# Attention probability·value product: softmax denominators from a ones column in V, with new V layouts in DRAM and SBUF

A Trainium2 kernel in Tile, reviewed for correctness before it was run.

## The reference

~~~python
import jax, jax.numpy as jnp
from jax import lax
import numpy as np
D_MODEL = 1024
BATCH = 1
SEQ = 2048
DEPTH = 1
PLE_DIM = 256
MIX_WIDTH = D_MODEL
HEAD_DIM = 64
ATT_WIDTH = MIX_WIDTH // 2
N_ATT_HEADS = ATT_WIDTH // HEAD_DIM
SG_WIDTH = MIX_WIDTH - ATT_WIDTH
N_SG_GROUPS = 8
SG_GROUP_DIM = SG_WIDTH // N_SG_GROUPS
CHUNK = 128
Q_BLOCK = 128
D_FF = 4 * D_MODEL
IN_PROJ_WIDTH = 3 * ATT_WIDTH + N_ATT_HEADS + 2 * SG_WIDTH
EPS = 1e-6
kernel_name = "hybrid_fox_gmlp_sandwich_ple"
def rms_norm(x, g):
    xf = x.astype(jnp.float32)
    y = xf * lax.rsqrt(jnp.mean(xf * xf, axis=-1, keepdims=True) + EPS)
    return (y * g.astype(jnp.float32)).astype(x.dtype)
def layer_norm(x, g, b):
    xf = x.astype(jnp.float32)
    mu = jnp.mean(xf, axis=-1, keepdims=True)
    xc = xf - mu
    y = xc * lax.rsqrt(jnp.mean(xc * xc, axis=-1, keepdims=True) + EPS)
    return (y * g.astype(jnp.float32) + b.astype(jnp.float32)).astype(x.dtype)
def forgetting_attention(q, k, v, f_logit):
    B, S, H, Dh = q.shape
    nb = S // Q_BLOCK
    log_f = jax.nn.log_sigmoid(f_logit.astype(jnp.float32))
    c = jnp.transpose(jnp.cumsum(log_f, axis=1), (0, 2, 1))
    qh = jnp.transpose(q, (0, 2, 1, 3)).astype(jnp.float32) * (Dh ** -0.5)
    kh = jnp.transpose(k, (0, 2, 1, 3)).astype(jnp.float32)
    vh = jnp.transpose(v, (0, 2, 1, 3)).astype(jnp.float32)
    q_blocks = jnp.transpose(qh.reshape(B, H, nb, Q_BLOCK, Dh), (2, 0, 1, 3, 4))
    cq_blocks = jnp.transpose(c.reshape(B, H, nb, Q_BLOCK), (2, 0, 1, 3))
    k_pos = jnp.arange(S)
    def one_block(args):
        qb, cqb, bi = args
        q_pos = bi * Q_BLOCK + jnp.arange(Q_BLOCK)
        logits = (jnp.einsum('bhqd,bhkd->bhqk', qb, kh)
                  + cqb[..., :, None] - c[..., None, :])
        causal = k_pos[None, :] <= q_pos[:, None]
        logits = jnp.where(causal, logits, -jnp.inf)
        probs = jax.nn.softmax(logits, axis=-1)
        return jnp.einsum('bhqk,bhkd->bhqd', probs, vh)
    out = lax.map(one_block, (q_blocks, cq_blocks, jnp.arange(nb)))
    out = jnp.transpose(out, (1, 0, 3, 2, 4)).reshape(B, S, H * Dh)
    return out.astype(q.dtype)
def chunked_spatial_gating(u, v, ln_g, ln_b, w_s, b_s):
    B, S, _ = u.shape
    nc = S // CHUNK
    u = jax.nn.gelu(u)
    v = layer_norm(jax.nn.gelu(v), ln_g, ln_b)
    vc = v.reshape(B, nc, CHUNK, N_SG_GROUPS, SG_GROUP_DIM)
    mask = jnp.tril(jnp.ones((CHUNK, CHUNK), dtype=w_s.dtype))
    w = w_s * mask[None]
    mixed = (jnp.einsum('gts,bcsgd->bctgd', w, vc)
             + jnp.transpose(b_s)[None, None, :, :, None])
    return u * mixed.reshape(B, S, SG_WIDTH)
def setup_inputs(seed: int = 0) -> dict:
    key = jax.random.key(seed)
    ks = jax.random.split(key, 24)
    n = jax.random.normal
    f32 = jnp.float32
    def gain(k, shape):
        return 1.0 + 0.05 * n(k, shape, f32)
    x = n(ks[0], (BATCH, SEQ, D_MODEL), f32)
    p = n(ks[1], (DEPTH, BATCH, SEQ, PLE_DIM), f32)
    w_in = n(ks[2], (DEPTH, D_MODEL, IN_PROJ_WIDTH), f32) * D_MODEL ** -0.5
    f_bias = (jnp.linspace(1.0, 5.0, N_ATT_HEADS, dtype=f32)[None, :]
              + 0.1 * n(ks[3], (DEPTH, N_ATT_HEADS), f32))
    sg_ln_g = gain(ks[4], (DEPTH, SG_WIDTH))
    sg_ln_b = 0.02 * n(ks[5], (DEPTH, SG_WIDTH), f32)
    sg_w = n(ks[6], (DEPTH, N_SG_GROUPS, CHUNK, CHUNK), f32) * CHUNK ** -0.5
    sg_b = 1.0 + 0.02 * n(ks[7], (DEPTH, N_SG_GROUPS, CHUNK), f32)
    att_out_g = gain(ks[8], (DEPTH, ATT_WIDTH))
    sg_out_g = gain(ks[9], (DEPTH, SG_WIDTH))
    w_out = n(ks[10], (DEPTH, MIX_WIDTH, D_MODEL), f32) * MIX_WIDTH ** -0.5
    pre_mix_g = gain(ks[11], (DEPTH, D_MODEL))
    post_mix_g = gain(ks[12], (DEPTH, D_MODEL))
    pre_ffn_g = gain(ks[13], (DEPTH, D_MODEL))
    post_ffn_g = gain(ks[14], (DEPTH, D_MODEL))
    w_ff1 = n(ks[15], (DEPTH, D_MODEL, D_FF), f32) * D_MODEL ** -0.5
    w_ff2 = n(ks[16], (DEPTH, D_FF, D_MODEL), f32) * D_FF ** -0.5
    ple_w = n(ks[17], (DEPTH, PLE_DIM, D_MODEL), f32) * PLE_DIM ** -0.5
    ple_gate_w = n(ks[18], (DEPTH, D_MODEL, D_MODEL), f32) * D_MODEL ** -0.5
    ple_gate_b = 0.02 * n(ks[19], (DEPTH, D_MODEL), f32)
    return {"x": x, "p": p, "w_in": w_in, "f_bias": f_bias,
            "sg_ln_g": sg_ln_g, "sg_ln_b": sg_ln_b, "sg_w": sg_w, "sg_b": sg_b,
            "att_out_g": att_out_g, "sg_out_g": sg_out_g, "w_out": w_out,
            "pre_mix_g": pre_mix_g, "post_mix_g": post_mix_g,
            "pre_ffn_g": pre_ffn_g, "post_ffn_g": post_ffn_g,
            "w_ff1": w_ff1, "w_ff2": w_ff2,
            "ple_w": ple_w, "ple_gate_w": ple_gate_w, "ple_gate_b": ple_gate_b}
def reference(x, p, w_in, f_bias, sg_ln_g, sg_ln_b, sg_w, sg_b, att_out_g, sg_out_g,
              w_out, pre_mix_g, post_mix_g, pre_ffn_g, post_ffn_g, w_ff1, w_ff2,
              ple_w, ple_gate_w, ple_gate_b):
    B, S, _ = x.shape
    splits = [ATT_WIDTH, 2 * ATT_WIDTH, 3 * ATT_WIDTH,
              3 * ATT_WIDTH + N_ATT_HEADS, 3 * ATT_WIDTH + N_ATT_HEADS + SG_WIDTH]
    h = x
    for i in range(DEPTH):
        a = rms_norm(h, pre_mix_g[i])
        z = a @ w_in[i]
        q, k, v, f, u_sg, v_sg = jnp.split(z, splits, axis=-1)
        q = q.reshape(B, S, N_ATT_HEADS, HEAD_DIM)
        k = k.reshape(B, S, N_ATT_HEADS, HEAD_DIM)
        v = v.reshape(B, S, N_ATT_HEADS, HEAD_DIM)
        y_att = forgetting_attention(q, k, v, f + f_bias[i])
        y_sg = chunked_spatial_gating(u_sg, v_sg, sg_ln_g[i], sg_ln_b[i],
                                      sg_w[i], sg_b[i])
        y = jnp.concatenate([rms_norm(y_att, att_out_g[i]),
                             rms_norm(y_sg, sg_out_g[i])], axis=-1)
        h = h + rms_norm(y @ w_out[i], post_mix_g[i])
        c = rms_norm(h, pre_ffn_g[i])
        ff = jnp.square(jax.nn.relu(c @ w_ff1[i])) @ w_ff2[i]
        h = h + rms_norm(ff, post_ffn_g[i])
        gate = jax.nn.sigmoid(h @ ple_gate_w[i] + ple_gate_b[i])
        h = h + gate * (p[i] @ ple_w[i])
    return h
_drawn_inputs = setup_inputs
def setup_inputs(seed=0):
    import zlib
    import numpy as np
    out = dict(_drawn_inputs(seed))
    spreads = {}
    factors = {'sg_ln_g': 25.573, 'sg_ln_b': 59.997, 'sg_b': 45.445, 'ple_gate_b': 29.08}
    for name, (base, spread) in spreads.items():
        noise = np.random.default_rng([zlib.crc32(name.encode()), seed]).standard_normal(out[name].shape)
        drawn = base * np.exp(spread * noise) if base else spread * noise
        out[name] = __import__('jax').numpy.asarray(drawn.astype(out[name].dtype))
    for name, factor in factors.items():
        out[name] = (out[name] * factor).astype(out[name].dtype)
    return out
~~~

## The kernel before

This version passed the check below.

Parts that the change does not touch are left out, as marked.

~~~python
from collections import deque
from contextlib import ExitStack
import concourse.bass as bass
import concourse.tile as tile
from concourse import mybir
from concourse.masks import make_identity
from concourse._compat import with_exitstack
F32 = mybir.dt.float32
F32R = mybir.dt.float32r
AF = mybir.ActivationFunctionType
ALU = mybir.AluOpType
AX = mybir.AxisListType
PSUM = bass.MemoryType.PSUM
DRAM = bass.MemoryType.DRAM
P = 128
S = 2048
D = 1024
H = 8
HD = 64
AW = 512
FF = 4096
PLE = 256
NT = S // P
TB = 512
NB = S // TB
KC = D // P
EPS = 1e-6
NEG = -1e30
@with_exitstack
def trunk(ctx, tc, x, p, w_in, f_bias, sg_ln_g, sg_ln_b, sg_w, sg_b, att_out_g, sg_out_g,
# ... lines 31 to 33 left out
    def pool(stack, name, bufs=1, space=None, side="left"):
        kw = {} if space is None else {"space": space}
        return stack.enter_context(tc.tile_pool(name=name, bufs=bufs, side=side, reuse_waits="tile", **kw))
    sc, ve, po, pe, sy = nc.scalar, nc.vector, nc.gpsimd, nc.tensor, nc.sync
    x, p, out = x[0], p[0, 0], out[0]
    w_in, w_out, w_ff1, w_ff2 = w_in[0], w_out[0], w_ff1[0], w_ff2[0]
    ple_w, ple_gate_w = ple_w[0], ple_gate_w[0]
    dram = ctx.enter_context(tc.tile_pool(name="dram", bufs=1, space=DRAM))
    qS = dram.tile([NB, H, P + 2, TB], F32, name="qS")
    kS = dram.tile([NB, H, P + 2, TB], F32, name="kS")
    vS = dram.tile([NB, H, P, 4, P], F32, name="vS")
    ysS = dram.tile([NT, P, 4, 2, P], F32, name="ysS")
    attS = dram.tile([S, AW], F32, name="attS")
    hS = dram.tile([S, D], F32, name="hS")
    yS = dram.tile([S, D], F32, name="yS")
    cS = dram.tile([KC, P, S], F32, name="cS")
    jS = dram.tile([7, 3, P, 2, 512], F32, name="jS")
    hidC = dram.tile([2, 16, 8, P, 512], F32, name="hidC")
    const = ctx.enter_context(tc.tile_pool(name="const", bufs=1))
    ident = const.tile([P, P], F32, name="ident")
    make_identity(nc, ident)
    mhalf = const.tile([P, 8], F32, name="mhalf")
    ve.memset(mhalf, -0.5)
    hr_all = const.tile([P, NT], F32, name="hr_all")
    mix_stack = ExitStack()
    const1 = mix_stack.enter_context(tc.tile_pool(name="const1", bufs=1))
    widep = mix_stack.enter_context(tc.tile_pool(name="widep", bufs=1))
    c_all = const1.tile([P, NT, H], F32, name="c_all")
    c0_all = const1.tile([P, NB, H], F32, name="c0_all")
    dmask_r = const1.tile([P, P], F32R, name="dmask")
    dmask = dmask_r.bitcast(F32)
    ve.memset(dmask, 0.0)
    po.affine_select(out=dmask_r, in_=dmask, pattern=[[-1, P]], compare_op=ALU.is_ge, fill=NEG,
                     base=0, channel_multiplier=1)
    ident_r = const1.tile([P, P], F32R, name="ident_r")
    ve.tensor_copy(ident_r, ident)
    def bcast(pool, name, v, n):
        t = pool.tile([P, n], F32, name=name)
        sy.dma_start(t, v[0].partition_broadcast(P))
        return t
    def per_part(pool, name, v, n):
        t = pool.tile([P, n], F32, name=name)
        sy.dma_start(t, v[0].rearrange("(k p) -> p k", p=P))
        return t
    def split(dst, src, hi="pool", lo="dve"):
        if hi == "pool":
            po.tensor_scalar(dst[:, 0], src, 1.0, 0.0, ALU.mult, ALU.add)
        elif hi == "act":
            sc.copy(dst[:, 0], src)
        else:
            ve.tensor_copy(dst[:, 0], src)
        e = {"dve": ve, "pool": po}[lo]
        e.tensor_tensor(dst[:, 1], src, dst[:, 0].bitcast(F32), ALU.subtract)
    def mm3(ps, l, r, first, last):
        pe.matmul(ps, l[0], r[0], start=first, stop=False)
        pe.matmul(ps, l[0], r[1], start=False, stop=False)
        pe.matmul(ps, l[1], r[0], start=False, stop=last)
    def rstd_of(pool, ss, n, width, name="rstd"):
        r = pool.tile([P, n], F32, name=name)
        ve.tensor_scalar(r, ss, 1.0 / width, EPS, ALU.mult, ALU.add)
        po.tensor_tensor(r, r, mhalf[:, :n], ALU.pow)
        return r
    def evac_split(dst, ps, scale, lo_out=None):
        sc.activation(dst[:, 0], ps, AF.Copy, scale=scale)
        ve.scalar_tensor_tensor(dst[:, 1], ps, scale, dst[:, 0].bitcast(F32), ALU.mult, ALU.subtract)
    mph = ExitStack()
    pmph = ExitStack()
    mst = pool(mph, "mst", side="right")
    msm = pool(mph, "msm", 2, side="right")
    pM = pool(pmph, "pM", 2, PSUM)
    more_m = []
    turn_m = 0
    def place_m():
# ... lines 107 to 109 left out
        return p.tile([P, 512], F32, name="pM" if p is pM else "pM3")
    NKM = 2
    KM = [mst.tile([P, TB], F32R, name=f"KM{e}") for e in range(NKM)]
    QM = [mst.tile([P, TB], F32R, name=f"QM{e}") for e in range(2)]
    for t in KM + QM:
        ve.memset(t.bitcast(F32), 0.0)
    for t in QM:
        ve.memset(t[HD:HD + 2].bitcast(F32), 1.0)
    def maxima(b):
        def rows(h, mh):
            ps = place_m()
            pe.transpose(ps[:8, :P], mh.rearrange("p a b -> p (a b)").bitcast(F32), ident)
            mr = msm.tile([8, P], F32, name="mr", bufs=1)
            sc.copy(mr, ps[:8, :P])
            for l in range(2):
                sy.dma_start(qS[b, h, P + l].rearrange("(t i) -> t i", i=P), mr[4 * l:4 * l + 4])
        last = None
        ps = place_m()
        pe.matmul(ps[:, :H], ident[:, 0:1].broadcast_to([P, P]), c_all[:, 4 * b], start=True, stop=True)
        ve.tensor_copy(c0_all[:, b], ps[:, :H])
        n = 0
        for h in range(H):
            q = QM[h % 2]
            sc.dma_start(q[:HD].bitcast(F32), qS[b, h, :HD])
            mx = msm.tile([P, 4, 6], F32, name="mx")
            po.memset(mx, NEG)
            for c in range(b + 1):
                km = KM[n % NKM]
                n += 1
                sc.dma_start(km[:HD + 2].bitcast(F32), kS[c, h, HD:])
                for tt in range(4):
                    w = TB if c < b else P * (tt + 1)
                    ps = place_m()
                    pe.matmul(ps[:, :w], q[:, tt * P:(tt + 1) * P], km[:, :w], start=True, stop=True)
                    full = w if c < b else w - P
                    if full:
                        ve.tensor_reduce(mx[:, tt, c:c + 1], ps[:, :full], AX.X, ALU.max)
                    if c == b:
                        dg = ps[:, w - P:w]
                        ve.tensor_tensor_reduce(out=dg, in0=dg, in1=dmask, scale=1.0, scalar=NEG,
                                                op0=ALU.add, op1=ALU.max, accum_out=mx[:, tt, 5:6])
                    yield
            if last is not None:
                rows(*last)
            m = msm.tile([P, 4], F32, name="m")
            ve.tensor_reduce(m, mx, AX.X, ALU.max)
            ve.tensor_scalar(m, m, -1.0, c0_all[:, b, h:h + 1], ALU.mult, ALU.subtract)
            mh = msm.tile([P, 2, 4], F32R, name="mh")
            ve.tensor_copy(mh[:, 0], m)
            ve.tensor_tensor(mh[:, 1], m, mh[:, 0].bitcast(F32), ALU.subtract)
            last = (h, mh)
            yield
# ... lines 162 to 165 left out
    def put_v(b, tt, ps, st):
        evac_split(st, ps, 1.0)
        for hl in range(2):
            sy.dma_start(vS[b, :, :, tt, hl * HD:(hl + 1) * HD].rearrange("h p d -> p h d"),
                         st[:, hl].bitcast(F32).rearrange("p (h d) -> p h d", d=HD))
    class Filler:
        def __init__(self, gen, parts, ticks):
            self.gen, self.rate, self.due, self.left = gen, parts / max(1, ticks), 0.0, parts
        def tick(self):
            self.due += self.rate
            while self.due >= 1.0 and self.left:
                self.due -= 1.0
                self.left -= 1
# ... lines 179 to 182 left out
    wide = [widep.tile([P, 2, 512], F32R, name=f"wide{e}") for e in range(16)]
    with ExitStack() as ph:
        cst = pool(ph, "cst1", 1)
        stg = pool(ph, "stg", 2)
        small = pool(ph, "small1", 2)
        wrp = pool(ph, "wrp", 3)
        wsp = pool(ph, "wsp", 12)
# ... lines 190 to 195 left out
        WARM, LO_DVE, SGW = 12, (4, 6, 7), 4
        MT, LN0, PLAN, XN = 22, 8, (11, 14, 18), (11, 12, 13, 14)
        g_pre = cst.tile([P, KC], F32, name="g_pre")
        g_sgo = cst.tile([P, 4], F32, name="g_sgo")
        fb = cst.tile([P, H], F32, name="fb")
        lng = cst.tile([P, AW], F32, name="lng")
        lnb = cst.tile([P, AW], F32, name="lnb")
        sgb = cst.tile([P, H], F32, name="sgb")
        ones = cst.tile([P, P], F32, name="ones")
        upper = cst.tile([P, P], F32, name="upper")
        sgwT = cst.tile([P, H, 2, P], F32R, name="sgwT")
        csum = cst.tile([P, NB + 1, H], F32, name="csum")
        def prep_consts():
# ... lines 209 to 214 left out
            ve.memset(ones, 1.0)
            po.affine_select(out=upper, in_=ones, pattern=[[1, P]], compare_op=ALU.is_ge, fill=0.0,
                             base=0, channel_multiplier=-1)
        def prep_sgw():
            wn = xin.tile([P, D], F32, name="xt").rearrange("p (g s) -> p g s", s=P)
            sy.dma_start(wn, sg_w[0].rearrange("g t s -> t g s"))
            po.affine_select(out=wn, in_=wn, pattern=[[0, H], [-1, P]], compare_op=ALU.is_ge, fill=0.0,
                             base=0, channel_multiplier=1)
            for g0 in (0, 4):
                ps = ptp.tile([P, 4, P], F32, name="tp")
                for g in range(4):
                    pe.transpose(ps[:, g], wn[:, g0 + g], ident)
                sc.copy(sgwT[:, g0:g0 + 4, 0], ps)
                ve.tensor_tensor(sgwT[:, g0:g0 + 4, 1], ps, sgwT[:, g0:g0 + 4, 0].bitcast(F32), ALU.subtract)
        def x_load(b, tts=range(4), st=None):
            st = st or {"xs": [], "ss": small.tile([P, 4, 2], F32, name="xss")}
            for tt in tts:
                xt = xin.tile([P, D], F32, name="xt")
# ... lines 233 to 236 left out
        def x_norm(st, parts, rest=None):
            ss = st["ss"]
            for t0, t1 in parts:
                for tt in range(t0, t1):
                    for hf in range(2):
# ... lines 242 to 246 left out
                        junk = sg1.tile([P, 512], F32, name="junk")
# ... lines 248 to 254 left out
        def x_turn(st, b, kc, aT):
            ps = ptp.tile([P, 4, P], F32, name="tp")
# ... lines 257 to 261 left out
        def x_turn_tile(st, tt, aT):
            for k4 in range(0, KC, 4):
                ps = ptp.tile([P, 4, P], F32, name="tp")
# ... lines 265 to 268 left out
        def wgroup(c0, width, places=None, raws=()):
            ts = []
            for kc in range(KC):
                raw = raws[kc] if kc < len(raws) else wrp.tile([P, 512], F32, name="wraw")
                sy.dma_start(raw[:, :width], w_in[kc * P:(kc + 1) * P, c0:c0 + width])
                t = places[kc] if places else wsp.tile([P, 2, 512], F32R, name="wsp")
# ... lines 275 to 278 left out
        GROUPS = ((2224, 344), (1880, 344), (1536, 344), (0, 512), (512, 512), (1024, 512))
        def block(b, aT, hooks, fill, first=None):
            ug, gv, wt = first or (sg1.tile([P, 4, AW], F32, name="ug"), sg1.tile([P, 4, AW], F32, name="gv"), None)
            s1 = small.tile([P, 4, 2], F32, name="s1")
            ss = small.tile([P, 4], F32, name="lnss")
            mu = small.tile([P, 4], F32, name="mu")
            zf = small.tile([P, 4, H], F32, name="zf")
            vn = sg1.tile([P, 2, 4, AW], F32R, name="vn")
            e = small.tile([P, 4, H], F32, name="lse")
            s_ = small.tile([P, 4, H], F32, name="lss")
            s2 = small.tile([P, 4, H], F32, name="lss2")
            pl = small.tile([P, 4, H], F32, name="lpl")
            car = small.tile([P, 5, H], F32, name="car")
            yss = small.tile([P, 4], F32, name="yss")
# ... lines 293 to 295 left out
            def uv_done(tt, ps):
# ... lines 297 to 301 left out
                junk = sg1.tile([P, 512], F32, name="junk")
# ... lines 303 to 306 left out
            def qk_done(dst, scale):
                def done(pr, ps):
                    st = stg.tile([P, 2, TB], F32R, name="stg")
# ... lines 310 to 316 left out
            def v_done(tt, ps):
                put_v(b, tt, ps, stg.tile([P, 2, TB], F32R, name="stg"))
# ... lines 319 to 337 left out
            def run_sum():
                ps = pmx.tile([P, 512], F32, name="pmx")
# ... lines 340 to 342 left out
            def turn_sum():
                ps = pmx.tile([P, 512], F32, name="pmx")
                for tt in range(4):
                    pe.transpose(ps[:H, tt * P:(tt + 1) * P], c_all[:, 4 * b + tt], ident)
                cT = small.tile([H, 2, TB], F32R, name="cT", bufs=1)
# ... lines 348 to 358 left out
            def mix(g2):
                ps = pmx.tile([P, 512], F32, name="pmx")
# ... lines 361 to 366 left out
            def y_norm():
                for tt in range(4):
                    junk = sg1.tile([P, 512], F32, name="junk")
# ... lines 370 to 373 left out
            def y_turn(fc):
                ps = ptp.tile([P, 4, P], F32, name="tp")
                for tt in range(4):
                    pe.transpose(ps[:, tt], ys[:, tt, fc * P:(fc + 1) * P], ident)
                st = stg.tile([P, 2, TB], F32R, name="stg")
# ... lines 379 to 400 left out
            for gi, (c0, width) in enumerate(GROUPS):
                if gi == 5 and b == NB - 1:
                    break
                for n in range(4):
                    ps = pacc.tile([P, 512], F32, name="pacc")
# ... lines 406 to 418 left out
                    for f in hooks.get(i, ()):
                        f()
                    if n == 3 and gi + 1 < len(GROUPS):
                        wt = wgroup(*GROUPS[gi + 1], wide[:KC] if gi == 4 and b == NB - 1 else None)
        NX0 = 2
        st = x_load(0, range(NX0))
        sy.dma_start(g_pre, pre_mix_g[0].rearrange("(k p) -> p k", p=P))
        ug0 = sg1.tile([P, 4, AW], F32, name="ug")
        gv0 = sg1.tile([P, 4, AW], F32, name="gv")
        warm = ptp.tile([P, 4, P], F32, name="tp")
        for n in range(WARM):
            pe.matmul(warm.rearrange("p a b -> p (a b)"), KM[0][:, :P], KM[0], start=True, stop=True)
        aT = wide[:KC]
        for tt in range(NX0):
# ... lines 433 to 437 left out
        prep_consts()
        for b in range(NB):
            hooks = {i: [] for i in range(24)}
            if b == 0:
                for i in range(2):
                    hooks[i] += [lambda i=i: x_norm(st, ((2 + i, 3 + i),)), lambda i=i: x_turn_tile(st, 2 + i, wide)]
                hooks[SGW].append(prep_sgw)
            fill = Filler(maxima(b - 1), m_units(b - 1), (23 if b < NB - 1 else MT) * KC) if b else Filler(iter(()), 0, 1)
            nxt = []
            if b + 1 < NB:
                box = {}
                hooks[7].append(lambda: box.update(x_load(b + 1)))
# ... lines 450 to 453 left out
            block(b, aT, hooks, fill, None if b else (ug0, gv0, wt0))
            if b < NB - 1:
                fill.drain()
            aT = nxt
    more_m.clear()
    ph = ExitStack()
    aph = ExitStack()
    cst = pool(ph, "cst2")
    yp = pool(ph, "yp")
    wsm = pool(ph, "wsm", 2)
    pT = pool(ph, "pT", 1, PSUM)
    pW = pool(ph, "pW", 1, PSUM)
    acs = pool(aph, "acs", side="right")
    acv = pool(aph, "acv", side="right")
    small = pool(aph, "small2", 2, side="right")
    pp = pool(aph, "pp", 5, side="right")
    accp = pool(aph, "accp", 2, side="right")
    pS = pool(aph, "pS", 2, PSUM, side="right")
    pO = pool(aph, "pO", 2, PSUM, side="right")
    g_att = cst.tile([P, AW], F32, name="g_att")
    g_post = cst.tile([P, D], F32, name="g_post")
    KCOLS = 2 * S
    NQ = 3
    KA = acs.tile([P, KCOLS], F32R, name="KA")
    KS = acs.tile([P, KCOLS], F32R, name="KS")
    V = acv.tile([P, KCOLS // P, P], F32R, name="V")
    QB = [acs.tile([P, TB], F32R, name=f"QB{e}") for e in range(NQ)]
    QS = [acs.tile([P, TB], F32R, name=f"QS{e}") for e in range(NQ)]
    w_o = [wide[2 * kc:2 * kc + 2] for kc in range(KC)]
    def pad_q(e):
        ve.memset(QB[e][HD:].bitcast(F32), 0.0)
    def pad_k(c):
        cs = slice(c * TB, (c + 1) * TB)
        (ve if c < PADV else po).memset(KA[HD:, cs].bitcast(F32), 1.0)
    PADV = 1
    for c in range(NQ):
        pad_q(c)
    for c in range(KCOLS // TB):
        pad_k(c)
    wo_raw = {}
    DQA = 1
    def load_wo(n):
        kc, hs = n // 2, slice(n % 2 * 512, (n % 2 + 1) * 512)
        wo_raw[n] = yp.tile([P, 512], F32, name="xt2", bufs=2)
        sy.dma_start(wo_raw[n], w_out[kc * P:(kc + 1) * P, hs])
    def wo_hi(n):
        sc.copy(w_o[n // 2][n % 2][:, 0], wo_raw[n])
    def wo_lo(n):
        w = w_o[n // 2][n % 2]
        ve.tensor_tensor(w[:, 1], wo_raw.pop(n), w[:, 0].bitcast(F32), ALU.subtract)
    blk = {}
    def bias_of(b):
# ... lines 506 to 508 left out
        bias = small.tile([P, NT, H], F32, name="bias", bufs=2)
        ve.scalar_tensor_tensor(bias[:, :n], c_all[:, :n], -1.0,
                                c0_all[:, b].unsqueeze(1).broadcast_to([P, n, H]), ALU.mult, ALU.add)
        blk[b] = bias
        return blk[b]
    heads = [(b, h) for h in range(H) for b in range(2)] + [(b, h) for b in range(2, NB) for h in range(H)]
    def slot(k):
        b, h = heads[k]
        n = TB * (b + 1)
        return h % 4 * 2 * TB if b < 2 else KCOLS - n if b == 2 and h % 2 else (h % (KCOLS // n)) * n
    def qset(k):
        return k % NQ
    def dq(k):
        return sc if k < DQA else sy
    def load_kv(k):
        b, h = heads[k]
        bs = slice(int(b == 1), b + 1)
        k0, k1 = slot(k) + bs.start * TB, slot(k) + (b + 1) * TB
        def places(t):
            return t[:, k0:k1].bitcast(F32).rearrange("p (n t) -> p n t", t=TB)
        dq(k).dma_start(places(KS), kS[bs, h, :P].rearrange("n p t -> p n t"))
        dq(k).dma_start(places(KA)[:HD], kS[bs, h, HD:P].rearrange("n p t -> p n t"))
        dq(k).dma_start(V[:, k0 // P:k1 // P].bitcast(F32).rearrange("p (n t) d -> p n t d", t=4),
                     vS[bs, h].rearrange("n p t d -> p n t d"))
    def load_q(k):
        b, h = heads[k]
        e = qset(k)
        dq(k).dma_start(QS[e][:HD].bitcast(F32), qS[b, h, :HD])
        dq(k).dma_start(QS[e][HD:].bitcast(F32), qS[b, h, :HD])
        dq(k).dma_start(QB[e][:HD + 2].bitcast(F32), qS[b, h, HD:])
    accs, outs = {}, {}
    HI_DVE = ((), (), (1,), (1, 4, 7, 10))
    SUM_DVE = ((), (), (), (2, 5, 8, 11))
    HL_POOL = ((1,), (), (), ())
    def scores(k, j):
        b, h = heads[k]
        k0 = slot(k)
        e = qset(k)
        off = max(0, j - 4 * b) * P
        js = slice(k0 + j * P, k0 + (j + 1) * P)
        ps = pS.tile([P, 512], F32, name="pS")
        pe.matmul(ps[:, off:], KS[:, js], QS[e][:, off:], start=True, stop=False)
        diag = j >= 4 * b
        by_pe = diag and b < MASKB
        pe.matmul(ps[:, off:], KA[:, js], QB[e][:, off:], start=False, stop=not by_pe)
        if by_pe:
            pe.matmul(ps[:, off:off + P], dmask_r, ident_r, start=False, stop=True)
        if j == 0:
            accs[k] = accp.tile([P, TB], F32, name="acc")
        acc = accs[k]
        pr = acc if j == 0 else pp.tile([P, TB], F32, name="pr")
        sc.activation(pr[:, off:], ps[:, off:], AF.Exp, bias=bias_of(b)[:, j, h:h + 1])
        if diag and not by_pe:
            po.affine_select(out=pr[:, off:off + P], in_=pr[:, off:off + P], pattern=[[1, P]],
                             compare_op=ALU.is_ge, fill=0.0, base=0, channel_multiplier=-1)
        hl = pp.tile([P, 2, TB], F32R, name="hl")
        on_pool = j % 12 in HL_POOL[b]
        if on_pool:
            po.tensor_scalar(hl[:, 0, off:], pr[:, off:], 1.0, 0.0, ALU.mult, ALU.add)
        elif j % 12 in HI_DVE[b]:
            ve.tensor_copy(hl[:, 0, off:], pr[:, off:])
        else:
            sc.copy(hl[:, 0, off:], pr[:, off:])
        (po if on_pool else ve).tensor_tensor(hl[:, 1, off:], pr[:, off:], hl[:, 0, off:].bitcast(F32), ALU.subtract)
        if j:
            (ve if on_pool or j % 12 in SUM_DVE[b] else po).tensor_tensor(acc[:, off:], acc[:, off:], pr[:, off:], ALU.add)
        return hl
    def weigh(k, j, hl):
        b, h = heads[k]
        nj = 4 * (b + 1)
        off = max(0, j - 4 * b) * P
        if j == 0:
            outs[k] = pO.tile([P, 512], F32, name="pO")
        o = outs[k]
        vj = V[:, slot(k) // P + j]
        pe.matmul(o[:, off:], vj, hl[:, 0, off:], start=j == 0, stop=False)
        pe.matmul(o[:, off:], vj, hl[:, 1, off:], start=False, stop=j == nj - 1)
    def finish(k):
        b, h = heads[k]
        os = accp.tile([P, TB], F32, name="os", bufs=1)
        sc.copy(os, outs.pop(k))
        acc = accs.pop(k)
        yield
        lt = pT.tile([P, 4, P], F32, name="pT")
        for tt in range(4):
            pe.transpose(lt[:, tt], acc[:, tt * P:(tt + 1) * P], ident)
        l = small.tile([P, 4], F32, name="l")
        ve.tensor_reduce(l, lt, AX.X, ALU.add)
        ve.reciprocal(l, l)
        yield
        yt = pT.tile([P, 4, P], F32, name="pT")
        for tt in range(4):
            pe.transpose(yt[:, tt], os[:, tt * P:(tt + 1) * P], ident)
        lo = small.tile([P, 4, HD], F32, name="ylo", bufs=1)
        sc.copy(lo, yt[:, :, HD:])
        ve.tensor_tensor(lo, yt[:, :, :HD], lo, ALU.add)
        yo = small.tile([P, 4, HD], F32, name="yo")
        if k == len(heads) - 1:
            ve.tensor_tensor(tail_yn[0][:, AW - HD:], lo[:, 0], l[:, 0:1].broadcast_to([P, HD]), ALU.mult)
        ve.tensor_tensor(yo, lo, l.unsqueeze(2).broadcast_to([P, 4, HD]), ALU.mult)
        sy.dma_start(attS[b * TB:(b + 1) * TB, h * HD:(h + 1) * HD].rearrange("(a p) d -> p a d", p=P), yo)
        yield
    def project(b):
        def load(tt, width=AW):
            r0 = b * TB + tt * P
            yn = yp.tile([P, AW], F32, name="yn", bufs=2)
            sy.dma_start(yn[:, :width], attS[r0:r0 + P, :width])
            return yn
        def square(yn):
            ss = wsm.tile([P, 1], F32, name="ass")
            junk = yp.tile([P, AW], F32, name="yjunk")
            sc.activation(junk, yn, AF.Square, accum_out=ss)
            return rstd_of(wsm, ss, 1, AW, "ar")
        def normal(yn, r):
            ve.scalar_tensor_tensor(yn, yn, r, g_att, ALU.mult, ALU.mult)
        def load_ys(tt):
            t = yp.tile([P, 4, 2, P], F32R, name="ysT")
            sy.dma_start(t.bitcast(F32), ysS[4 * b + tt])
            return t
        last = b == NB - 1
        ys_t = load_ys(0)
        yn = load(0, AW - HD if last else AW)
        if last:
            tail_yn.append(yn)
        yield
        if not last:
            yield
        r_yn = square(yn)
        yield
        normal(yn, r_yn)
        yield
        if not last:
            yield
        nb = 2 * last
        rest = deque()
        def tail(r0, zs, xs, ss2):
            hss = wsm.tile([P, 2], F32, name="hss")
            r = wsm.tile([P, 1], F32, name="zr")
            def scale():
                ve.tensor_tensor(ss2[:, 0:1], ss2[:, 0:1], ss2[:, 1:2], ALU.add)
                ve.tensor_scalar(r, ss2[:, 0:1], 1.0 / D, EPS, ALU.mult, ALU.add)
                po.tensor_tensor(r, r, mhalf[:, :1], ALU.pow)
            def normed(hf):
                ve.scalar_tensor_tensor(zs[hf], zs[hf], r, g_post[:, hf * 512:(hf + 1) * 512], ALU.mult, ALU.mult)
            def added(hf):
                ve.tensor_tensor(zs[hf], zs[hf], xs[hf], ALU.add)
                sy.dma_start(hS[r0:r0 + P, hf * 512:(hf + 1) * 512], zs[hf])
                junk = yp.tile([P, AW], F32, name="yjunk")
                sc.activation(junk, zs[hf], AF.Square, accum_out=hss[:, hf:hf + 1])
            def of_h():
                ve.tensor_tensor(hss[:, 0:1], hss[:, 0:1], hss[:, 1:2], ALU.add)
                hr = hr_all[:, r0 // P:r0 // P + 1]
                ve.tensor_scalar(hr, hss[:, 0:1], 1.0 / D, EPS, ALU.mult, ALU.add)
                po.tensor_tensor(hr, hr, mhalf[:, :1], ALU.pow)
            rest.extend((scale, *[lambda: None] * GAP, lambda: normed(0), lambda: added(0),
                         lambda: normed(1), lambda: added(1), of_h))
        for tt in range(4):
            r0 = b * TB + tt * P
            ps = pT.tile([P, 4, P], F32, name="pT")
            for fc in range(4):
                pe.transpose(ps[:, fc], yn[:, fc * P:(fc + 1) * P], ident)
            if tt < 3:
                yn = load(tt + 1)
            ya_t = yp.tile([P, 2, 4, P], F32R, name="yaT", bufs=2)
# ... lines 673 to 675 left out
            ss2 = wsm.tile([P, 2], F32, name="zss")
            zs, xs, pss = [None] * 2, [], []
            if last and tt == 0:
                parts = ((0, (4, 5, 6, 7)), (1, (4, 5, 6, 7)), (0, (3, 2, 0, 1)), (1, (3, 2, 0, 1)))
            else:
                parts = ((0, (4, 5, 6, 7, 3, 2, 0, 1)), (1, (4, 5, 6, 7, 3, 2, 0, 1)))
            n = 0
            for hf, kcs in parts:
                if kcs[0] == 4:
                    nm = "pM" if pm_free and nb % 3 else "pW"
                    pss.append((pM if nm == "pM" else pW).tile([P, 512], F32, name=nm))
                    nb += 1
                for kc in kcs:
# ... lines 689 to 691 left out
                    if n in (6, 7):
                        xs.append(yp.tile([P, 512], F32, name="xt2", bufs=2))
                        sy.dma_start(xs[-1], x[r0:r0 + P, (n - 6) * 512:(n - 5) * 512])
                    if tt < 3:
                        if n == YSQ:
                            r_yn = square(yn)
                        if n == YNO:
                            normal(yn, r_yn)
                        if hf == 1 and kc == 7:
                            ys_t = load_ys(tt + 1)
                    if kc == 1:
                        zs[hf] = yp.tile([P, 512], F32, name="z2", bufs=2)
                        sc.copy(zs[hf], pss[hf])
                        junk = yp.tile([P, AW], F32, name="yjunk")
                        sc.activation(junk, zs[hf], AF.Square, accum_out=ss2[:, hf:hf + 1])
# ... lines 707 to 709 left out
        while rest:
            rest.popleft()()
            if not last:
                yield
    YSQ, YNO = 8, 13
    MASKB = 4
    PREPT = 54
    GAP = 2
    FIN = (0, 2, 4)
    LA = 4
    NPROJ = 5 + 4 * 17 + 6
    tail_yn = []
    P2PARTS = 105
    LVSTEPS = 54
# ... lines 724 to 726 left out
    hls = {}
    late = None
    pm_free = False
    kv_next = q_next = 0
    def fetch(k):
        nonlocal kv_next, q_next
        while q_next < len(heads) and q_next <= k + NQ - 1:
            load_q(q_next)
            if q_next < 2:
# ... lines 736 to 738 left out
        while kv_next < len(heads):
            b = heads[kv_next][0]
            if kv_next > (k + 6 if b < 2 else k + 1) and not (kv_next == 2 * H and k >= 2 * H - 4):
                break
            load_kv(kv_next)
            kv_next += 1
    class Spread:
        def __init__(self, *gens):
            self.gens, self.due = list(gens), 0.0
        def tick(self, rate):
            self.due += rate
            while self.due >= 1.0 and self.gens:
                if next(self.gens[0], "end") == "end":
                    self.gens.pop(0)
                else:
                    self.due -= 1.0
        def drain(self):
            while self.gens:
                for _ in self.gens.pop(0):
                    pass
    def late_v():
        for tt in range(4):
            ps = pW.tile([P, 512], F32, name="pW")
# ... lines 762 to 766 left out
            put_v(NB - 1, tt, ps, pp.tile([P, 2, TB], F32R, name="hl"))
            yield
            yield
    lv = Spread(late_v())
    mx3 = Spread(fill.gen, maxima(NB - 1))
    proj = Spread()
    n3 = m_units(NB - 1)
    m01 = (M3PART * n3 + fill.left) / MEND
    rates = {0: (m01, 0), 1: (m01, 0), 2: ((1 - M3PART) * n3 / 94, P2PARTS / 96),
             3: (0, (3 * NPROJ - P2PARTS) / 120)}
    ahead = 0
    WOS = 12
    WO0, WOH, WOL = 56, 2, 4
    WO = {i: n for i, n in zip([WO0 + n * WOS // 4 for n in range(16)], (8, 9, 10, 11, 12, 13, 14, 15, 6, 7, 4, 5, 0, 1, 2, 3))}
    fetch(0)
    for i, (k, j) in enumerate(steps):
        b, h = heads[k]
        if j == 0 and k:
            fetch(k)
        if b == 3 and not pm_free:
            mx3.drain()
            pm_free = True
        mx3.tick(rates[b][0] if i < MEND or b > 1 else 0)
        if b < 2:
            lv.tick(40 / LVSTEPS)
        while ahead < len(steps) and ahead <= i + LA:
            hls[steps[ahead]] = scores(*steps[ahead])
            ahead += 1
# ... lines 795 to 797 left out
        for d, f in ((0, load_wo), (WOH, wo_hi), (WOL, wo_lo)):
            if i - d in WO:
                f(WO[i - d])
        weigh(k, j, hls.pop((k, j)))
        if late is not None and (j in (0, 1, 3) if b == 0 else j in FIN):
            bb, hh = heads[late[0]]
            if next(late[1], "end") == "end":
                late = None
                if hh == H - 1:
                    proj.gens.append(project(bb))
        if j == nstep[k] - 1:
            if late is not None:
                bb, hh = heads[late[0]]
                for _ in late[1]:
                    pass
                if hh == H - 1:
                    proj.gens.append(project(bb))
            late = (k, finish(k))
            if k == len(heads) - 1:
                proj.drain()
                last_proj = project(NB - 1)
                next(last_proj)
        proj.tick(rates[b][1])
    for _ in late[1]:
        pass
    aph.close()
    mph.close()
    TF = 1024
    FCH = 256
    TMP = 3
    NF = FF // FCH
    KH = KC // 2
    NBF = S // TF
    ft = ctx.enter_context(ExitStack())
    fr = ExitStack()
    fps = ctx.enter_context(ExitStack())
    fsm = pool(ft, "fsm", side="right")
    small = pool(ft, "small3", 2, side="right")
    tmp = pool(ft, "tmp", TMP, side="right")
    ctx3 = pool(ft, "ctx3", side="right")
    cta = pool(fr, "cta", side="right")
    w1s = ExitStack()
    w1q = pool(w1s, "w1q", side="right")
    pf1 = pool(fps, "pf1", 3, PSUM, side="right")
    g_pf = per_part(fsm, "g_pf", pre_ffn_g, KC)
    v_t = fsm.tile([P, 512], F32, name="v")
    x_t = fsm.tile([P, 512], F32, name="x")
    ng_pf = fsm.tile([P, KC], F32, name="ng_pf")
    ve.tensor_scalar(ng_pf, g_pf, -1.0, None, ALU.mult)
    ws = [fsm.tile([P, 4, P], F32, name=f"ws{e}") for e in range(2)]
    px = [w1q.tile([P, 4, P], F32, name=f"px{e}") for e in range(3)]
    def w1_places(pl):
        all = pl.tile([P, 3, KC, P], F32, name="w1raw")
        return all, [all[:, e] for e in range(3)]
    def w1_pieces(pl):
        return [pl.tile([P, 2, 4, P], F32R, name=f"w1p{e}") for e in range(3)]
    _, w1raw = w1_places(w1q)
    LATE = (6, 3, 7, 2, 4)
    B = [[None] * KH for _ in range(8)]
    early = [ctx3.tile([P, 2, 512], F32R, name=f"B{m}_2") for m in (1, 3, 2)]
    kept = [ctx3.tile([P, 2, 512], F32R, name=f"B{m}_1") for m in LATE]
    for k in range(2):
        for m in range(1, 8):
            B[m][k] = kept[LATE.index(m)] if k and m in LATE else cta.tile([P, 2, 512], F32R, name=f"B{m}_{k}")
    for m, t in zip((1, 3, 2), early):
        B[m][2] = t
    Bn = [row[:] for row in B]
    def halves_of(dst, src, hi, lo):
        if hi == "act":
            sc.copy(dst[:, 0], src)
# ... lines 868 to 872 left out
    def new_ps():
        nonlocal nps
        nps += 1
        if pf2 is None or nps % 8 < 3:
            return pf1.tile([P, 512], F32, name="pf1")
        return pf2.tile([P, 512], F32, name="pf2")
    def new_tmp():
        return tmp.tile([P, 512], F32, name="tmp")
# ... lines 881 to 993 left out
    for k in range(2, KH):
        for m in range(1, 8):
            if B[m][k] is None:
                B[m][k] = Bn[m][k] = ctb.tile([P, 2, 512], F32R, name=f"B{m}_{k}")
    order1 = (1, 5, 6, 3, 7, 2, 4)
    NU = NBF * NF
# ... lines 1000 to 1080 left out
    pl += [jt.tile([P, 512], F32, name=f"j{e}") for e in range(6)] * 2
    jraw3 = [jt.tile([P, 512], F32, name=f"r{e}") for e in range(4)]
# ... lines 1083 to 1166 left out
    def post(b, th, tt, lo, hi):
        r0 = b * TF + th * 512 + tt * P
        ss = small.tile([P, 2], F32, name="fss")
# ... lines 1170 to 1181 left out
    JR = (1, 1, 2, 2, 2, 2, 1)
    NEXT = [[(1, 2), (1, 3)], [(5, 2), (5, 3)], [(6, 1)], [(3, 1), (6, 2), (6, 3)], [(7, 1), (3, 2), (3, 3)],
            [(2, 1), (7, 2), (7, 3)], [(4, 1), (2, 2), (2, 3), (4, 2), (4, 3)]]
    for i, (u, n, ks) in enumerate(run):
        if i == len(JR):
# ... lines 1187 to 1191 left out
            for t in ((0, 0), (0, 1), (1, 0), (1, 1), 5, 6):
                hq[t] = hqp.tile([P, 512], F32, name="hq" + str(t).strip("()").replace(", ", "_"))
            for k in range(2):
                for m in range(1, 8):
                    if not (k and m in LATE):
                        Bn[m][k] = ctc.tile([P, 2, 512], F32R, name=f"C{m}_{k}")
        if i == first_of[NF - 1]:
            fill.drain()
        if i == hold:
# ... lines 1201 to 1206 left out
            chain.append(lrp.tile([P, 4, 512], F32, name="T_0"))
            LR += [lrp.tile([P, 512], F32, name=f"lr{e}") for e in range(4)]
            w1all, w1raw = w1_places(w1q)
            w1p = w1_pieces(w1q)
            LT += [lrq.tile([P, 2, 512], F32R, name=f"L{e}") for e in range(3)]
            RT += [lrq.tile([P, 2, 512], F32R, name=f"R{e}") for e in range(3)]
# ... lines 1213 to 1236 left out
    chain += [kb1.tile([P, 4, 512], F32, name=f"T_{n}") for n in range(1, 4)]
    b22 += [kb0.tile([P, 4, 512], F32, name=f"B22_{n}") for n in range(4)]
    acc = {(th, hf): [accp.tile([P, 512], F32, name=f"acc{th}{hf}_{tt}") for tt in range(4)]
# ... lines 1240 to 1246 left out
    junk = gcs.tile([P, 512], F32, name="junk3")
    pTs = gcs.tile([P, 2, 2, 2, P], F32R, name="pT4")
# ... lines 1249 to 1317 left out
    def places1():
        kst[1].close()
        wgp = pool(fl, "wgp1")
        wgpl.extend(wgp.tile([P, 2, 512], F32R, name=f"wg{e}") for e in range(6))
    def places2():
        kst[0].close()
        wgp = pool(fr, "wgp2", side="right")
        wgpl.extend(wgp.tile([P, 2, 512], F32R, name=f"wh{e}") for e in range(6))
        hT.extend(wgp.tile([P, 2, 512], F32R, name=f"hT{e}") for e in range(2))
# ... lines 1327 to 1352 left out
    for i, (b, m, k) in enumerate(steps2):
# ... lines 1354 to 1361 left out
        L, R = ops2.pop(i)
# ... lines 1363 to 1389 left out
_INS = ["x", "p", "w_in", "f_bias", "sg_ln_g", "sg_ln_b", "sg_w", "sg_b", "att_out_g", "sg_out_g",
        "w_out", "pre_mix_g", "post_mix_g", "pre_ffn_g", "post_ffn_g", "w_ff1", "w_ff2",
        "ple_w", "ple_gate_w", "ple_gate_b"]
def kernel(**inputs):
# ... lines 1394 to 1398 left out
    for name in _INS:
        a = _np.ascontiguousarray(inputs[name])
        arrays[f"in_{name}_dram"] = a
        args.append(nc.dram_tensor(f"in_{name}_dram", a.shape, mybir.dt.from_np(a.dtype), kind="ExternalInput").ap())
    args.append(nc.dram_tensor("out_0_dram", (1, S, D), F32, kind="ExternalOutput").ap())
# ... lines 1404 to 1408 left out
~~~

## The change

The softmax denominators move off the vector and GpSimd engines and onto the tensor engine. V gains a 65th column, 1.0 beside the high part and 0.0 beside the low part, so row 64 of the output accumulates the probability sum while rows 0 to 63 accumulate the weighted values through three split products. The running `acc` tile, its adds, its transposes and the high/low recombination go away, so `finish` has one transpose pass and one reciprocal. `vS` is laid out as head, partition, tile so that the high and low halves load straight into their places.

~~~diff
--- before.py
+++ after.py
@@ -40,9 +40,9 @@
     ple_w, ple_gate_w = ple_w[0], ple_gate_w[0]
     dram = ctx.enter_context(tc.tile_pool(name="dram", bufs=1, space=DRAM))
     qS = dram.tile([NB, H, P + 2, TB], F32, name="qS")
     kS = dram.tile([NB, H, P + 2, TB], F32, name="kS")
-    vS = dram.tile([NB, H, P, 4, P], F32, name="vS")
+    vS = dram.tile([H, P, NT, P], F32, name="vS")
     ysS = dram.tile([NT, P, 4, 2, P], F32, name="ysS")
     attS = dram.tile([S, AW], F32, name="attS")
     hS = dram.tile([S, D], F32, name="hS")
     yS = dram.tile([S, D], F32, name="yS")
@@ -165,9 +165,9 @@
         return H * (4 * (b + 1) + 1) + 1
     def put_v(b, tt, ps, st):
         evac_split(st, ps, 1.0)
         for hl in range(2):
-            sy.dma_start(vS[b, :, :, tt, hl * HD:(hl + 1) * HD].rearrange("h p d -> p h d"),
+            sy.dma_start(vS[:, :, 4 * b + tt, hl * HD:(hl + 1) * HD].rearrange("h p d -> p h d"),
                          st[:, hl].bitcast(F32).rearrange("p (h d) -> p h d", d=HD))
     class Filler:
         def __init__(self, gen, parts, ticks):
             self.gen, self.rate, self.due, self.left = gen, parts / max(1, ticks), 0.0, parts
@@ -466,18 +466,20 @@
     acs = pool(aph, "acs", side="right")
     acv = pool(aph, "acv", side="right")
     small = pool(aph, "small2", 2, side="right")
     pp = pool(aph, "pp", 5, side="right")
-    accp = pool(aph, "accp", 2, side="right")
+    osp = pool(aph, "osp", 1, side="right")
     pS = pool(aph, "pS", 2, PSUM, side="right")
     pO = pool(aph, "pO", 2, PSUM, side="right")
     g_att = cst.tile([P, AW], F32, name="g_att")
     g_post = cst.tile([P, D], F32, name="g_post")
     KCOLS = 2 * S
     NQ = 3
     KA = acs.tile([P, KCOLS], F32R, name="KA")
     KS = acs.tile([P, KCOLS], F32R, name="KS")
-    V = acv.tile([P, KCOLS // P, P], F32R, name="V")
+    V = acv.tile([P, KCOLS // P, 2, HD + 1], F32R, name="V")
+    for hl in range(2):
+        po.memset(V[:, :, hl, HD:].bitcast(F32), 1.0 - hl)
     QB = [acs.tile([P, TB], F32R, name=f"QB{e}") for e in range(NQ)]
     QS = [acs.tile([P, TB], F32R, name=f"QS{e}") for e in range(NQ)]
     w_o = [wide[2 * kc:2 * kc + 2] for kc in range(KC)]
     def pad_q(e):
@@ -527,20 +529,19 @@
         def places(t):
             return t[:, k0:k1].bitcast(F32).rearrange("p (n t) -> p n t", t=TB)
         dq(k).dma_start(places(KS), kS[bs, h, :P].rearrange("n p t -> p n t"))
         dq(k).dma_start(places(KA)[:HD], kS[bs, h, HD:P].rearrange("n p t -> p n t"))
-        dq(k).dma_start(V[:, k0 // P:k1 // P].bitcast(F32).rearrange("p (n t) d -> p n t d", t=4),
-                     vS[bs, h].rearrange("n p t d -> p n t d"))
+        for hl in range(2):
+            dq(k).dma_start(V[:, k0 // P:k1 // P, hl, :HD].bitcast(F32),
+                            vS[h, :, 4 * bs.start:4 * bs.stop, hl * HD:(hl + 1) * HD])
     def load_q(k):
         b, h = heads[k]
         e = qset(k)
         dq(k).dma_start(QS[e][:HD].bitcast(F32), qS[b, h, :HD])
         dq(k).dma_start(QS[e][HD:].bitcast(F32), qS[b, h, :HD])
         dq(k).dma_start(QB[e][:HD + 2].bitcast(F32), qS[b, h, HD:])
-    accs, outs = {}, {}
+    outs = {}
     HI_DVE = ((), (), (1,), (1, 4, 7, 10))
-    SUM_DVE = ((), (), (), (2, 5, 8, 11))
-    HL_POOL = ((1,), (), (), ())
     def scores(k, j):
         b, h = heads[k]
         k0 = slot(k)
         e = qset(k)
@@ -552,27 +553,19 @@
         by_pe = diag and b < MASKB
         pe.matmul(ps[:, off:], KA[:, js], QB[e][:, off:], start=False, stop=not by_pe)
         if by_pe:
             pe.matmul(ps[:, off:off + P], dmask_r, ident_r, start=False, stop=True)
-        if j == 0:
-            accs[k] = accp.tile([P, TB], F32, name="acc")
-        acc = accs[k]
-        pr = acc if j == 0 else pp.tile([P, TB], F32, name="pr")
+        pr = pp.tile([P, TB], F32, name="pr")
         sc.activation(pr[:, off:], ps[:, off:], AF.Exp, bias=bias_of(b)[:, j, h:h + 1])
         if diag and not by_pe:
             po.affine_select(out=pr[:, off:off + P], in_=pr[:, off:off + P], pattern=[[1, P]],
                              compare_op=ALU.is_ge, fill=0.0, base=0, channel_multiplier=-1)
         hl = pp.tile([P, 2, TB], F32R, name="hl")
-        on_pool = j % 12 in HL_POOL[b]
-        if on_pool:
-            po.tensor_scalar(hl[:, 0, off:], pr[:, off:], 1.0, 0.0, ALU.mult, ALU.add)
-        elif j % 12 in HI_DVE[b]:
+        if j % 12 in HI_DVE[b]:
             ve.tensor_copy(hl[:, 0, off:], pr[:, off:])
         else:
             sc.copy(hl[:, 0, off:], pr[:, off:])
-        (po if on_pool else ve).tensor_tensor(hl[:, 1, off:], pr[:, off:], hl[:, 0, off:].bitcast(F32), ALU.subtract)
-        if j:
-            (ve if on_pool or j % 12 in SUM_DVE[b] else po).tensor_tensor(acc[:, off:], acc[:, off:], pr[:, off:], ALU.add)
+        ve.tensor_tensor(hl[:, 1, off:], pr[:, off:], hl[:, 0, off:].bitcast(F32), ALU.subtract)
         return hl
     def weigh(k, j, hl):
         b, h = heads[k]
         nj = 4 * (b + 1)
@@ -580,33 +573,26 @@
         if j == 0:
             outs[k] = pO.tile([P, 512], F32, name="pO")
         o = outs[k]
         vj = V[:, slot(k) // P + j]
-        pe.matmul(o[:, off:], vj, hl[:, 0, off:], start=j == 0, stop=False)
-        pe.matmul(o[:, off:], vj, hl[:, 1, off:], start=False, stop=j == nj - 1)
+        o = o[:HD + 1, off:]
+        pe.matmul(o, vj[:, 0], hl[:, 0, off:], start=j == 0, stop=False)
+        pe.matmul(o, vj[:, 1], hl[:, 0, off:], start=False, stop=False)
+        pe.matmul(o, vj[:, 0], hl[:, 1, off:], start=False, stop=j == nj - 1)
     def finish(k):
         b, h = heads[k]
-        os = accp.tile([P, TB], F32, name="os", bufs=1)
-        sc.copy(os, outs.pop(k))
-        acc = accs.pop(k)
-        yield
-        lt = pT.tile([P, 4, P], F32, name="pT")
-        for tt in range(4):
-            pe.transpose(lt[:, tt], acc[:, tt * P:(tt + 1) * P], ident)
-        l = small.tile([P, 4], F32, name="l")
-        ve.tensor_reduce(l, lt, AX.X, ALU.add)
-        ve.reciprocal(l, l)
+        os = osp.tile([HD + 1, TB], F32, name="os")
+        sc.copy(os, outs.pop(k)[:HD + 1])
         yield
         yt = pT.tile([P, 4, P], F32, name="pT")
         for tt in range(4):
-            pe.transpose(yt[:, tt], os[:, tt * P:(tt + 1) * P], ident)
-        lo = small.tile([P, 4, HD], F32, name="ylo", bufs=1)
-        sc.copy(lo, yt[:, :, HD:])
-        ve.tensor_tensor(lo, yt[:, :, :HD], lo, ALU.add)
+            pe.transpose(yt[:, tt, :HD + 1], os[:, tt * P:(tt + 1) * P], ident[:HD + 1, :HD + 1])
+        l = small.tile([P, 4], F32, name="l")
+        ve.reciprocal(l, yt[:, :, HD])
         yo = small.tile([P, 4, HD], F32, name="yo")
         if k == len(heads) - 1:
-            ve.tensor_tensor(tail_yn[0][:, AW - HD:], lo[:, 0], l[:, 0:1].broadcast_to([P, HD]), ALU.mult)
-        ve.tensor_tensor(yo, lo, l.unsqueeze(2).broadcast_to([P, 4, HD]), ALU.mult)
+            ve.tensor_tensor(tail_yn[0][:, AW - HD:], yt[:, 0, :HD], l[:, 0:1].broadcast_to([P, HD]), ALU.mult)
+        ve.tensor_tensor(yo, yt[:, :, :HD], l.unsqueeze(2).broadcast_to([P, 4, HD]), ALU.mult)
         sy.dma_start(attS[b * TB:(b + 1) * TB, h * HD:(h + 1) * HD].rearrange("(a p) d -> p a d", p=P), yo)
         yield
     def project(b):
         def load(tt, width=AW):
@@ -714,9 +700,9 @@
     YSQ, YNO = 8, 13
     MASKB = 4
     PREPT = 54
     GAP = 2
-    FIN = (0, 2, 4)
+    FIN = (0, 2)
     LA = 4
     NPROJ = 5 + 4 * 17 + 6
     tail_yn = []
     P2PARTS = 105
@@ -798,9 +784,9 @@
         for d, f in ((0, load_wo), (WOH, wo_hi), (WOL, wo_lo)):
             if i - d in WO:
                 f(WO[i - d])
         weigh(k, j, hls.pop((k, j)))
-        if late is not None and (j in (0, 1, 3) if b == 0 else j in FIN):
+        if late is not None and j in FIN:
             bb, hh = heads[late[0]]
             if next(late[1], "end") == "end":
                 late = None
                 if hh == H - 1:
~~~

## The check

The check is the build for the chip, then a run in the instruction-level simulator with its race detector on. The run must end, and the outputs must be finite and agree with the reference within bounds. The ways it can end:

A. it passes
B. a data race: two accesses to the same memory (SBUF, PSUM or DRAM) that nothing orders, a PSUM bank conflict among them
C. a semaphore race: a wait that different increments can meet, or an increment or clear that is not ordered with a wait and can change what the wait sees
D. deadlock or hang: instructions wait on each other for ever, whether the build finds the cycle, the simulator stops, or the run times out
E. NaN or inf turns up in an output or on the way
F. wrong values: finite, but they differ from the reference by more than the check allows
G. a read of memory that was never written or still holds another tile's data, or an access out of bounds
H. the build refuses the kernel: no space, an operand or instruction that the hardware rules do not allow, or a check of the builder such as low-precision accumulation
I. the chip stops the program with an error

## The review, before the run

**Accumulation in `pO`.** `weigh` issues three matmuls per step into `o[:HD + 1, off:]`. Only the first carries `start=j == 0`. At j = 0, `off = max(0, j - 4 * b) * P` is 0 for every b, so the opening matmul covers all 512 columns before any narrower diagonal step adds. `stop` falls on the third matmul of j = nj - 1.

The Trainium skill's PSUM page says the written bits are kept per 32-partition quadrant and column. With M = 65 the bits of partitions 65 to 95 are therefore set without data. Nothing reads them, because `sc.copy(os, outs.pop(k)[:HD + 1])` stops at row 64.

**Algebra.** Rows 0 to 63 hold hi·Vhi + hi·Vlo + lo·Vhi. The dropped lo·Vlo term is second order. Row 64 holds hi·1 + hi·0 + lo·1, the same sum that `acc` kept. Masked entries are already zero after Exp because `MASKB = 4` sends every diagonal through the PE mask. Columns below `off` receive neither value nor sum.

**V in SBUF.** `po.memset(V[:, :, hl, HD:].bitcast(F32), 1.0 - hl)` fills column 64 of all 32 slots, both halves. The loads write only `:HD`, so the ones and zeros survive every reload. Every byte of `vj[:, 0]` and `vj[:, 1]` is written before use. Tile orders the memset, both DMAs and the matmul reads on the one tile.

**DRAM `vS`.** `put_v` writes `vS[:, :, 4 * b + tt, ...]` as [P, 8, 64], matching `st`. The load takes n = 4·(bs.stop − bs.start) tiles. The SBUF side spans (k1 − k0)/P, the same n, including b = 1, which loads only block 1. Blocks 0 to 2 are stored in the first phase. Block 3 comes from `late_v`, paced to end before any b = 3 load. If the tracker treats the interleaved ranges as overlapping, the extra edges still follow program order, so they cost time and form no cycle.

**Slots.** `pr` now comes from `pp` at j = 0 too. It has five slots and dies inside `scores`. `hl` demand is unchanged: five in flight with `LA = 4`, plus `late_v` in code order. `outs` needs two `pO` banks, with k − 1 copied out at j = 0 of k. `os` has one slot, written at j = 0 and read at j = 2. `pT` is asked for once per head rather than twice.

**Generator count.** `finish` has two yields and `FIN = (0, 2)` gives two `next` calls, both within b = 0's four steps. The end-of-head drain still appends `project`, as before. `tail_yn[0]` is filled by `next(last_proj)` before the last `finish` runs.

**Space.** V grows from 16384 to 16640 bytes per partition. Two 2 KiB `acc` slots and `ylo` disappear. The later `accp.tile` calls come after `aph.close()`, so they cannot have depended on the removed pool.

**Transpose and evacuation.** `os` is [65, 128] per slice against `ident[:65, :65]`, giving [128, 65] in fp32. That avoids the pairing hazard of narrow transposes. All of `yt[:, :, :65]` is written and nothing beyond it is read. Each vector instruction has one PSUM input, within the limit on the same skill page; `l` sits in SBUF.

**Least trusted place.** `pe.matmul(o, vj[:, 1], ...)` is a float32r matmul with 65 stationary columns, starting 260 bytes after `vj[:, 0]`. The visible float32r matmuls all use 128 columns, so an odd width has no visible precedent. The Trainium skill's SBUF page asks only for element alignment, and 260 is a multiple of 4. Its PSUM page reports M = 70 with float32r forcing the full column group, which suggests partial widths are accepted. The moving and output widths stay 512, 384, 256 or 128. A builder rule against odd stationary counts remains possible but unsupported.

Chances: A 72%, B 3%, C 1%, D 3%, E 2%, F 4%, G 2%, H 12%, I 1%.

Forecast: A

## The result

The version passed the check. It also gave the right result on a Trainium2 chip.

## Which parts matter

Each of these was run through the same check:

- the change without its part at lines 44 to 169 (from `vS = dram.tile([NB, H, P, 4, P], F32, name="vS")`) of the kernel before: was refused by the build ("IndexError: slice (Some(0), Some(64), None) for dimension 3 is out of range [0, 4] for [4, 8, 128, 4, 128] /   line 1391, in kernel: trunk(tc, *args) /   line 767, in trunk: fetch(0)")
- the change without its part at lines 531 to 542 (from `dq(k).dma_start(V[:, k0 // P:k1 // P].bitcast(F32).rearrange("p (n t) `) of the kernel before: was refused by the build ("ValueError: Input dims and shape must have the same length. input_dims = [["p"], ["n", "t"], ["d"]], input_shape = [128, 4, 2, 65] /   line 1392, in kernel: trunk(tc, *args) /   line 768, in trunk: fetch(0)")

## Why

The change holds because each operand was narrowed or widened at every place that touches it, and the old orderings still apply.

**Layouts move together.** `vS = dram.tile([H, P, NT, P], F32, name="vS")` is written at tile `4 * b + tt` and read at `4 * bs.start:4 * bs.stop`. For b = 1 the slice is 1 to 2, which is 4 tiles, and `k0` to `k1` spans 512 columns, also 4 tiles. For b = 3 both sides have 16.

Two runs show that neither half stands alone. Without the new `vS` and `put_v`, the build stopped at `fetch(0)` with "slice (Some(0), Some(64), None) for dimension 3 is out of range [0, 4] for [4, 8, 128, 4, 128]". Without the new load, the old rearrange met "input_shape = [128, 4, 2, 65]" and was refused. Both slips are loud. They do not test the numerics.

**The ones column survives.** `po.memset(V[:, :, hl, HD:].bitcast(F32), 1.0 - hl)` runs once over all 32 slots, and every load writes only `:HD`. The two byte sets are disjoint, so reusing a V slot needs no new memset. Tile orders both before the matmul that reads all 65 columns.

The value must differ by half. With 1.0 in both, row 64 would hold hi + hi + lo, about twice the sum, and every attention output would be halved. The later row norm might hide most of that. Not run.

**Accumulation.** The three matmuls of every step of a head form one group in one `pO` bank. `start=j == 0` sits on the first only, and at j = 0 `off` is 0, so all 512 columns open. Row 64 receives hi·1, hi·0 and lo·1, already summed over the partitions; the removed `acc` held one partial sum per partition and left the rest to its transposes and `tensor_reduce`. Rows 0 to 63 lose only the lo·Vlo product, and the check shows the error stays within bounds. A `start` on the second matmul would have dropped the first product. Not run.

**Rows that no longer exist.** The output is now 65 partitions, so rows 65 to 127 are no longer written in this group. `sc.copy(os, outs.pop(k)[:HD + 1])` and `ident[:HD + 1, :HD + 1]` stop at the same row. The transposes fill columns 0 to 64 of each 128-wide slice of `yt`, and the readers use `yt[:, :, HD]` and `yt[:, :, :HD]`. A full-height copy would have read rows that this group never wrote. Not run.

**Slots and steps.** The `pO` tile of head k is first written in `weigh(k, 0)`. Its copy to `os` comes at j = 0 of head k + 1, after `weigh(k + 1, 0)` has taken the second bank. Head k + 2 asks for a bank only later, so the release precedes the request in code order.

The single `os` of head k is written at j = 0 and transposed at j = 2 of head k + 1; the last head is drained after the loop. `finish` has two yields and `FIN = (0, 2)` makes two calls. The generator's end is then met by the drain at the last step, which appends `project`. Three calls met three yields in the same way before.

**Not settled.** No run isolates the memset, the narrowed copy or the three-product sum. How far the values lie inside the bound is not shown, and neither is any timing. The hidden lines of `late_v` are known good only through the pass and the chip run.

## On a chip

The version gave the right result on a Trainium2 chip, so for these inputs the chip agreed with the simulator. The Trainium skill's PSUM page says a 65-row write sets written bits up to partition 95; the code reads no row of this output past 64, so the run does not test that effect. Speed on the chip, and whether the engines gained anything, rest on nothing shown.

## The review in hindsight

The forecast was right. The deciding steps were the row-64 algebra (hi·1 + hi·0 + lo·1), the check that loads write only `:HD` so the ones survive, and the check that the copy stops at row 64. The left-out runs bear on the `vS` section, but they stopped at `fetch(0)` on an index range and on a number of dimensions, so they show that its parts depend on each other and do not test the tile counts.

There is one loose reading. The review says the skill page "reports M = 70 with float32r forcing the full column group". The page gives M = 70 and adds float32r matmuls, which force the full column group, in a parenthesis, with partitions 0 to 95 cleared. It does not say that the float32r matmuls had M = 70, and it names no odd width for them, so it is weak evidence for a 65-column float32r operand. The 12% left on a build refusal was the fair way to carry that gap, and the build closed it.

A smaller one: the `late_v` line says "paced to end before any b = 3 load" without the count. `lv.tick(40 / LVSTEPS)` reaches 40 parts in 54 of the 96 steps with b below 2. That 40 parts cover the generator rests partly on lines left out.

## What to carry to other kernels

When a constant column rides along in a matmul operand to produce a sum, check that reloads of the tile never touch it and that the products formed from a split operand count the constant once (here 1.0 in the high part and 0.0 in the low part). When an output loses partitions, follow every reader (copy, transpose, identity, reduction) down to the same row count, because the rest is no longer written. A layout change shared by a store, a load and an on-chip tile has to land as one piece: here the change without its store side, and without its load side, was refused by the build on shapes. A mismatch that keeps the shapes legal need not be refused, so compare the index ranges as well.
